# A change to a kernel

A Trainium2 kernel in Tile for eight cores. Each change is traced through the code before it is run; then its result is given, and at the end why.

## The inputs

From the reference program:

~~~python
D_MODEL = 1024
BATCH = 1
SEQ = 128
DEPTH = 2
DEC_BATCH = 1
DEC_SEQ = 512
PAST_LEN = 128
GRID_W = 64
SC_WIDTH = D_MODEL // 2
SC_KERNEL = 3
N_HEADS = 8
QK_DIM = 64
V_DIM = 2 * QK_DIM
ATTN_WIDTH = N_HEADS * V_DIM
CF_WIDTH = D_MODEL // 2
CF_KERNEL = 31
D_FF = 4 * D_MODEL
N_BRANCH = 3
Q_BLOCK = 128
ROPE_BASE = 10000.0
EPS = 1e-6
IN_SIZES = (SC_WIDTH, SC_WIDTH, SC_WIDTH,
            N_HEADS * 2 * QK_DIM, N_HEADS * 2 * QK_DIM, ATTN_WIDTH,
            2 * CF_WIDTH, D_MODEL, D_MODEL, D_MODEL)
IN_COLS = 3 * SC_WIDTH + 2 * N_HEADS * 2 * QK_DIM + ATTN_WIDTH + 2 * CF_WIDTH + N_BRANCH * D_MODEL
kernel_name = "hybrid_diff_flow_gated_branches_step"
_drawn_inputs = setup_float32
def setup_float32(seed: int = 0) -> dict:
    key = jax.random.key(0)
    ks = jax.random.split(key, 40)
    def nrm(i, shape, scale):
        return jax.random.normal(ks[i], shape, jnp.float32) * scale
    def gain(i, shape):
        return 1.0 + 0.05 * jax.random.normal(ks[i], shape, jnp.float32)
    D, L = D_MODEL, DEPTH
    return {
        "x_prompt": nrm(0, (BATCH, SEQ, D), 1.0),
        "x_sample": nrm(1, (DEC_BATCH, DEC_SEQ, D), 1.0),
        "cache_k": nrm(2, (DEC_BATCH, L, PAST_LEN, N_HEADS, 2, QK_DIM), 1.0),
        "cache_v": nrm(3, (DEC_BATCH, L, PAST_LEN, N_HEADS, V_DIM), 1.0),
        "c": nrm(4, (DEC_BATCH, D), 1.0),
        "c_ctx": nrm(5, (D,), 1.0),
        "w_mod": nrm(6, (L, D, 6 * D), 0.5 * D ** -0.5),
        "b_mod": nrm(7, (L, 6 * D), 0.02),
        "g_pre_mix": gain(8, (L, D)),
        "g_post_mix": gain(9, (L, D)),
        "g_pre_mlp": gain(10, (L, D)),
        "g_post_mlp": gain(11, (L, D)),
        "w_in": nrm(12, (L, D, IN_COLS), D ** -0.5),
        "sc_conv_w": nrm(13, (L, SC_KERNEL, SC_WIDTH), SC_KERNEL ** -0.5),
        "sc_w_out": nrm(14, (L, SC_WIDTH, D), SC_WIDTH ** -0.5),
        "lam_q1": nrm(15, (L, QK_DIM), 0.1),
        "lam_k1": nrm(16, (L, QK_DIM), 0.1),
        "lam_q2": nrm(17, (L, QK_DIM), 0.1),
        "lam_k2": nrm(18, (L, QK_DIM), 0.1),
        "subln_g": gain(19, (L, V_DIM)),
        "attn_w_out": nrm(20, (L, ATTN_WIDTH, D), ATTN_WIDTH ** -0.5),
        "cf_conv_w": nrm(21, (L, CF_KERNEL, CF_WIDTH), CF_KERNEL ** -0.5),
        "cf_conv_b": nrm(22, (L, CF_WIDTH), 0.02),
        "cf_ln_g": gain(23, (L, CF_WIDTH)),
        "cf_ln_b": nrm(24, (L, CF_WIDTH), 0.02),
        "cf_w_out": nrm(25, (L, CF_WIDTH, D), CF_WIDTH ** -0.5),
        "cf_b_out": nrm(26, (L, D), 0.02),
        "w_o": nrm(27, (L, D, D), D ** -0.5),
        "w_ff1": nrm(28, (L, D, D_FF), D ** -0.5),
        "w_ff2": nrm(29, (L, D_FF, D), D_FF ** -0.5),
    }
def setup_float32(seed=0):
    import zlib
    import numpy as np
    out = dict(_drawn_inputs(seed))
    spreads = {}
    factors = {'g_post_mlp': 3.016,
     'lam_q1': 7.766,
     'lam_k1': 8.0,
     'lam_q2': 26.003,
     'lam_k2': 6.938,
     'subln_g': 24.623,
     'cf_conv_b': 8.0,
     'cf_ln_g': 27.529,
     'cf_ln_b': 64.0,
     'cf_b_out': 47.271,
     'g_post_mix': 2.789}
    for name, (base, spread) in spreads.items():
        noise = np.random.default_rng([zlib.crc32(name.encode()), seed]).standard_normal(out[name].shape)
        drawn = base * np.exp(spread * noise) if base else spread * noise
        out[name] = __import__('jax').numpy.asarray(drawn.astype(out[name].dtype))
    for name, factor in factors.items():
        out[name] = (out[name] * factor).astype(out[name].dtype)
    return out
def setup_inputs():
    return {k: jnp.asarray(v).astype(jnp.bfloat16) for k, v in setup_float32(0).items()}
~~~

## The kernel

This version passes the check below. Parts that the changes do not touch are left out, as marked.

~~~python
import contextlib
import math
import ml_dtypes
import numpy as np
import concourse.bass as bass
from concourse import mybir
BF = mybir.dt.bfloat16
F32 = mybir.dt.float32
ACT = mybir.ActivationFunctionType
ALU = mybir.AluOpType
AX = mybir.AxisListType
ENG = mybir.EngineType
GROUPS = [list(range(8))]
EPS = 1e-6
def input_shard_spec():
    return {}
def _tables():
    pos = np.arange(512)
    row, col = pos // 64, pos % 64
    inv = 10000.0 ** (-np.arange(16, dtype=np.float64) / 16)
    cos = np.zeros((128, 512), np.float32)
    sin = np.zeros((128, 512), np.float32)
    perm = np.zeros((128, 128), np.float32)
    for p in range(128):
        r = p % 64
        ang = (row if r < 32 else col) * inv[r % 16]
        cos[p] = np.cos(ang)
        lo = (r % 32) < 16
        sin[p] = -np.sin(ang) if lo else np.sin(ang)
        perm[p + 16 if lo else p - 16, p] = 1.0
    ident = np.eye(128, dtype=np.float32)
    ident2 = np.concatenate([np.eye(64), np.eye(64)], 0).astype(np.float32)
    blk = np.kron(np.eye(2), np.ones((64, 64))).astype(np.float32) / 512
    return np.concatenate([ident, ident2, blk, perm, cos, sin], 1).astype(ml_dtypes.bfloat16)
def kernel(tc, ins, outs):
    with contextlib.ExitStack() as ctx:
        _body(tc, ins, outs, ctx)
def _body(tc, ins, outs, ctx):
# ... lines 39 to 44 left out
    ap_ = ctx.enter_context(tc.sbuf_pool(name="acts", bufs=1))
# ... lines 46 to 49 left out
    def bank(b, name, dtype=F32):
        return pP.tile([128, 512 if dtype == F32 else 1024], dtype, name=name, tag=f"b{b}{dtype}", offset=2048 * b)
    def bank2(b, name):
        return pP.tile([128, 1024], F32, name=name, tag=f"bb{b}", offset=2048 * b)
    turn = {"f": 0, "n": 0}
    def psF(name, dtype=F32):
        turn["f"] ^= 1
        return bank(6 + turn["f"], name, dtype)
    def pair(b, name):
        return [bank(b, name), bank(b + 1, name)]
    def mm(out, lhsT, rhs, start, stop):
        return nc.tensor.matmul(out, lhsT=lhsT, rhs=rhs, start=start, stop=stop)
    def half(t, h):
        return t[h][:, 0:320].rearrange("p (d t) -> p d t", t=80)
    def after(dma, inst):
        tc.add_manual_dep(dma.ins, inst.ins.name, mybir.DependencyInfo(mybir.DependencyClass.Sync, mybir.DependencyReason.DATA), reason="pace the loads")
    cst = cp.tile([128, 1472], BF, name="cst")
# ... lines 67 to 69 left out
    vec = cp.tile([80, 128], BF, name="vec")
    nc.sync.dma_start(out=vec[0:8, :], in_=ins["c"].rearrange("a (k p) -> (a k) p", p=128))
    nc.sync.dma_start(out=vec[8:16, :], in_=ins["c_ctx"].rearrange("(k p) -> k p", p=128))
    wm = ins["w_mod"]
    xo = ap_.tile([80, 1024], BF, name="xo")
    nc.sync.dma_start(out=xo[0:64, :], in_=ins["x_sample"][0][bass.ds(pid * 64, 64), :])
    nc.sync.dma_start(out=xo[64:80, :], in_=ins["x_prompt"][0][bass.ds(pid * 16, 16), :])
    wmA = wp_.tile([128, 8, 256], BF, name="wmA", tag="wattn")
    nc.sync.dma_start(out=wmA[:], in_=wm[0].rearrange("(k p) c -> p k c", p=128)[:, :, bass.ds(pid * 256, 256)])
    bm = cp.tile([96, 128], BF, name="bm")
    for i, n in enumerate(("g_pre_mix", "g_post_mix", "g_pre_mlp", "g_post_mlp")):
        nc.sync.dma_start(out=vec[16 + i * 16:32 + i * 16, :], in_=ins[n].rearrange("l (k p) -> (l k) p", p=128))
    nc.sync.dma_start(out=bm[:], in_=ins["b_mod"].rearrange("l (k p) -> (l k) p", p=128))
    lamv = cp.tile([1, 4, 128], BF, name="lamv")
    for i, n in enumerate(("lam_q1", "lam_k1", "lam_q2", "lam_k2")):
        g.dma_start(out=lamv[0:1, i, :], in_=ins[n].rearrange("(a l) d -> a (l d)", a=1))
    W = {}
    def kp(w):
        return w.rearrange("(k p) c -> p k c", p=128)
    def small_loads():
        for c0 in (0, 64):
            nc.sync.dma_start(out=sv[0:62, c0:c0 + 64], in_=ins["cf_conv_w"].rearrange("l t c -> (l t) c")[:, bass.ds(pid * 64, 64)])
            nc.sync.dma_start(out=sv[62:68, c0:c0 + 64], in_=ins["sc_conv_w"].rearrange("l t c -> (l t) c")[:, bass.ds(pid * 64, 64)])
            nc.sync.dma_start(out=sv[68:70, c0:c0 + 64], in_=ins["cf_conv_b"][:, bass.ds(pid * 64, 64)])
            nc.sync.dma_start(out=sv[70:86, c0:c0 + 64], in_=ins["cf_ln_g"].rearrange("l (r c) -> (l r) c", c=64))
            nc.sync.dma_start(out=sv[86:102, c0:c0 + 64], in_=ins["cf_ln_b"].rearrange("l (r c) -> (l r) c", c=64))
        nc.sync.dma_start(out=sv[102:104, :], in_=ins["subln_g"][:, :])
        nc.sync.dma_start(out=cfb[0:1, :, :], in_=ins["cf_b_out"].rearrange("(a l) d -> a l d", a=1))
        nc.sync.dma_start(out=cst[:, 448:1472], in_=table[:, 448:1472])
    def load_win(l, between=None):
        wi = kp(ins["w_in"][l])
        qkv = wp_.tile([128, 8, 3, 128], BF, name="wqkv")
        r = []
        for j, o in enumerate((1536, 2560, 3584)):
            r.append(nc.sync.dma_start(out=qkv[:, :, j, :], in_=wi[:, :, bass.ds(pid * 128 + o, 128)]))
            if j == 0 and between is not None:
                between()
        ct = wp_.tile([128, 8, 5, 64], BF, name="wct")
        for slot, off in ((3, 1024), (4, 5120), (1, 512), (2, 4608), (0, 0)):
            r.append(nc.sync.dma_start(out=ct[:, :, slot, :], in_=wi[:, :, bass.ds(pid * 64 + off, 64)]))
        gt = wp_.tile([128, 8, 384], BF, name="wgt")
        for i in range(3):
            r.append(nc.sync.dma_start(out=gt[:, :, i * 128:i * 128 + 128], in_=wi[:, :, bass.ds(pid * 128 + 5632 + i * 1024, 128)]))
        W["qkv"], W["ct"], W["gt"] = qkv, ct, gt
        return r
    def load_cache(l):
        ck = wp_.tile([128, 128], BF, name="ck")
        r = [nc.sync.dma_start(out=ck[:], in_=ins["cache_k"][0, l].rearrange("t h c d -> t (h c d)")[:, bass.ds(pid * 128, 128)])]
        vall = wp_.tile([128, 5, 128], BF, name="vall")
        r.append(nc.sync.dma_start(out=vall[:, 0, :], in_=ins["cache_v"][0, l].rearrange("t h e -> t (h e)")[:, bass.ds(pid * 128, 128)]))
        W["ck"], W["vall"] = ck, vall
        return r
    def load_mid(l):
        aw = wp_.tile([128, 8, 1024], BF, name="wattn")
        sc = wp_.tile([128, 4, 1024], BF, name="wsc")
        cf = wp_.tile([128, 4, 1024], BF, name="wcf")
        wo = wp_.tile([128, 8, 1024], BF, name="wo")
        r = [nc.sync.dma_start(out=aw[:], in_=kp(ins["attn_w_out"][l])),
             nc.sync.dma_start(out=sc[:], in_=kp(ins["sc_w_out"][l])),
             nc.sync.dma_start(out=cf[:], in_=kp(ins["cf_w_out"][l])),
             nc.sync.dma_start(out=wo[:], in_=kp(ins["w_o"][l]))]
        W["aw"], W["sc"], W["cf"], W["wo"] = aw, sc, cf, wo
        return r
    def load_ff(l):
        f1 = wp_.tile([128, 8, 512], BF, name="wff1")
        f2 = wp_.tile([128, 4, 1024], BF, name="wff2")
        r = [nc.sync.dma_start(out=f1[:], in_=kp(ins["w_ff1"][l])[:, :, bass.ds(pid * 512, 512)]),
             nc.sync.dma_start(out=f2[:], in_=kp(ins["w_ff2"][l][bass.ds(pid * 512, 512), :]))]
        W["f1"], W["f2"] = f1, f2
        return r
    def const(name, shape, val, dt=F32):
        t = cp.tile(shape, dt, name=name)
        v.memset(t[:], val)
        return t
    ones = const("ones", [128, 128], 1.0, BF)
    n1024 = const("n1024", [128, 1], 1.0 / 1024, BF)
# ... lines 146 to 151 left out
    cfs = cp.tile([128, 544], BF, name="cfs")
    cfp = cp.tile([128, 160], BF, name="cfp")
    scs = cp.tile([128, 516], BF, name="scs")
    scp = cp.tile([128, 132], BF, name="scp")
    sv = cp.tile([104, 128], BF, name="sv")
    cfb = cp.tile([128, 2, 1024], BF, name="cfb")
    for t in (cfs, cfp, scs, scp, sv, cfb):
        v.memset(t[:], 0.0)
    def warm(n, cols=512):
        t = psF("warm")
        for _ in range(n):
            mm(t[:, 0:cols], ones[:], warm_src[:, 0:cols], True, True)
    dum = sp.tile([128, 1], F32, name="dum")
# ... lines 165 to 167 left out
    cv = cp.tile([128, 16], F32, name="cv")
    v.tensor_copy(cv[:], pv[:, 0:16])
    cth = cp.tile([128, 16], F32, name="cth")
    s.activation(cth[:], cv[:], ACT.Tanh, scale=0.5)
    cT = cp.tile([128, 2, 8], BF, name="cT")
    csil = cp.tile([128, 16], F32, name="csil")
    v.scalar_tensor_tensor(csil[:], cth[:], 1.0, cv[:], ALU.add, ALU.mult)
    v.tensor_scalar(cT[:].rearrange("p a k -> p (a k)"), csil[:], 0.5, None, ALU.mult)
    def mod_mm(pm, w, t, t_out):
        for k in range(8):
            mm(pm[:, t_out * 2:t_out * 2 + 2], w[:, k, t * 128:t * 128 + 128], cT[:, :, k], k == 0, k == 7)
    def send(stream, ops, kind):
        res = []
        with tc.collective(replica_groups=GROUPS, shared_outs=[o for o, _, _ in ops], sems=len(ops), stream=stream) as cc:
            incs = []
            for i, (o, a, pat) in enumerate(ops):
                incs.append(cc.remote_dma_broadcast_einops(o, a, remote_sem=cc.sems[i], **{kind: pat}))
            for i, (o, a, pat) in enumerate(ops):
                res.append(cc.wait_inc(cc.sems[i], incs[i], acquire=[o]))
        return res
    xres = ap_.tile([128, 8, 80], F32, name="xres")
    for hf in range(2):
# ... lines 190 to 195 left out
    vT = cp.tile([128, 80], F32, name="vT")
    v.tensor_copy(vT[:], pv[:, 0:80])
    pm = psF("pmA")
    for t in range(2):
        mod_mm(pm, wmA, t, t)
    mownA = ap_.tile([128, 4], F32, name="mownA")
    mown_i = v.tensor_copy(mownA[:], pm[:, 0:4])
    pb = psF("pb", BF)
    nc.tensor.transpose(pb[:, 0:96], bm[:], ident[0:96, 0:96])
    bT = cp.tile([128, 2, 48], F32, name="bT")
    v.tensor_copy(bT[:].rearrange("p l k -> p (l k)"), pb[:, 0:96])
    mallA = ap_.tile([128, 8, 4], F32, name="mallA")
    send("m", [(mallA[:], mownA[:], "R p f -> S p R f")], "repeat")
    sqt = ap_.tile([128, 8, 80], BF, name="sqt")
    def stat_mm(pr, k0, k1):
        for k in range(k0, k1):
            mm(pr[0:80, 0:1], sqt[:, k, :], n1024[:], k == 0, k == 7)
    def rstd_a(pr, eps):
        va = sp.tile([80, 1], F32, name="va")
        v.tensor_scalar(va[:], pr[0:80, 0:1], eps, None, ALU.add)
        return va
    def rstd_b(pr, va):
        rs = sp.tile([80, 1], BF, name="rs")
        g.tensor_tensor(rs[:], va[:], mhalf[0:80, 0:1], ALU.pow)
        mm(pr[:, 128:208], rs[:].broadcast_to([80, 128]), ident[0:80, 0:80], True, True)
        rb = sp.tile([128, 80], BF, name="rb")
        s.activation(rb[:], pr[:, 128:208], ACT.Copy)
        return rb
    def bc(rb):
        return rb[:].unsqueeze(1).broadcast_to([128, 4, 80])
    def post_norm_add(pt, gain, eps, ready=None, out=None):
        pg = ap_.tile([128, 8, 80], BF, name="pg")
        pr = psF("pr")
# ... lines 229 to 248 left out
    def pre_norm(S, H):
        pr = psF("pr2")
        xS = ap_.tile([128, 8, 80], BF, name="xS")
# ... lines 252 to 256 left out
        if S is not None:
            for h in range(2):
                hs = slice(h * 4, h * 4 + 4)
                v.tensor_tensor(xS[:, hs], xres[:, hs], S[:, hs], ALU.mult)
        va = rstd_a(pr, EPS)
        if S is not None:
            warm(2)
        rb = rstd_b(pr, va)
        if S is not None:
            warm(6)
        return rb, xS
    def pre_out(rb, xS, H):
        out = []
        for h in range(2):
            hs = slice(h * 4, h * 4 + 4)
            ho = ap_.tile([128, 4, 80], BF, name="hown", tag=f"hown{h}")
            v.tensor_tensor(xS[:, hs], xS[:, hs], bc(rb), ALU.mult)
            i = v.tensor_tensor(ho[:], xS[:, hs], H[:, hs], ALU.add)
            out += [ho[:, 0:2, :], ho[:, 2:4, :]]
        return out, i
    def gather_h(hown, tag):
        hh = [ap_.tile([128, 2, 8, 2, 80], BF, name=f"{tag}{i}") for i in range(2)]
        send("h", [(hh[i // 2][:, i % 2], hown[i], "R p k j -> S p R k j") for i in range(4)], "repeat")
        return lambda k: hh[k // 4][:, (k % 4) // 2, :, k % 2, :]
    rb0, xS0 = pre_norm(None, None)
    MOD = [cp.tile([128, 48, 2], F32, name=f"mod{l}") for l in range(2)]
    DER = [cp.tile([128, 4, 8, 2], F32, name=f"der{l}") for l in range(2)]
    def bias_mod(eng, l, a, b, src):
        eng.tensor_tensor(MOD[l][:, a:b, :].rearrange("p (r t) c -> p r t c", r=8), src,
                          bT[:, l, a:b].rearrange("p (r t) -> p r t", r=8).unsqueeze(3).broadcast_to([128, 8, (b - a) // 8, 2]), ALU.add)
    def derive(eng, l, i):
        b, add = ((1, 1.0), (2, 0.0), (4, 1.0), (5, 0.0))[i]
        gv = vT[:, 16 + i * 16 + l * 8:16 + i * 16 + l * 8 + 8].unsqueeze(2).broadcast_to([128, 8, 2])
        eng.scalar_tensor_tensor(DER[l][:, i, :, :], MOD[l][:, b * 8:b * 8 + 8, :], add, gv, ALU.add, ALU.mult)
    EXP = {}
    def expand(eng, l, n, dep=None):
        m, d = MOD[l], DER[l]
        src = {"S1": d[:, 0], "G1": d[:, 1], "S2": d[:, 2], "G2": d[:, 3], "H1": m[:, 0:8], "H2": m[:, 24:32]}[n]
        t = ap_.tile([128, 8, 80], BF, name=f"x{n}", tag=f"x{n}")
        for j0, j1, c in ((0, 64, 0), (64, 80, 1)):
            o, a = t[:, :, j0:j1], src[:, :, c:c + 1].broadcast_to([128, 8, j1 - j0])
            i = eng.tensor_copy(o, a)
            if dep is not None:
                after(i, dep)
        EXP[n] = t
    bias_mod(v, 0, 0, 16, mallA[:].rearrange("p r (t c) -> p r t c", c=2))
    derive(v, 0, 0)
    expand(v, 0, "S1")
    expand(g, 0, "H1")
    for h in range(2):
        hs = slice(h * 4, h * 4 + 4)
        v.tensor_tensor(xS0[:, hs], xres[:, hs], EXP["S1"][:, hs], ALU.mult)
    hown, hown_i = pre_out(rb0, xS0, EXP["H1"])
    hh = gather_h(hown, "h")
    first_loads = load_win(0, lambda: small_loads())
    first_loads += load_cache(0)
    for dm in first_loads[1:3]:
        after(dm, mown_i)
    for dm in first_loads[3:]:
        after(dm, hown_i)
    wmB = []
    for i, (pool, tag) in enumerate(((ap_, "h20"), (ap_, "h21"), (wp_, "kva0"), (wp_, "kva1"), (wp_, "wmx"))):
        t = pool.tile([128, 8, 256], BF, name=f"wmB{i}", tag=tag)
        off = pid * 512 + 2048 + i * 256 if i < 2 else pid * 768 + (i - 2) * 256
        nc.sync.dma_start(out=t[:], in_=kp(wm[0 if i < 2 else 1])[:, :, bass.ds(off, 256)])
        wmB.append(t)
    load_mid(0)
    load_ff(0)
    CW, SW, LNG, LNB, SUBG, CVB = [], [], [], [], [], []
    nlam = cp.tile([128, 2], F32, name="nlam")
    pv2 = psF("pv3", BF)
    nc.tensor.transpose(pv2[:, 0:104], sv[:], ident[0:104, 0:104])
    svT = cp.tile([128, 104], F32, name="svT")
    v.tensor_copy(svT[:], pv2[:, 0:104])
    def setup_layer(l, dep=None):
        def dp(i):
            if dep is not None:
                after(i, dep)
        wpt = cp.tile([128, 32], BF, name=f"wpt{l}")
        dp(g.memset(wpt[:], 0.0))
        dp(g.tensor_scalar(wpt[64:128, 1:32], svT[64:128, l * 31:l * 31 + 31], 0.5, None, ALU.mult))
        dp(g.tensor_scalar(wpt[0:64, 0:31], svT[0:64, l * 31:l * 31 + 31], 0.5, None, ALU.mult))
        cw = cp.tile([128, 32, 64], BF, name=f"cw{l}")
        dp(g.tensor_tensor(cw[:], ident2.unsqueeze(1).broadcast_to([128, 32, 64]), wpt[:].unsqueeze(2).broadcast_to([128, 32, 64]), ALU.mult))
        CW.append(cw)
        sw = cp.tile([128, 2, 2, 64], BF, name=f"sw{l}")
        dp(g.memset(sw[:], 0.0))
        b0 = 62 + l * 3
        for (rows, i, b, tap) in ((64, 0, 0, 0), (0, 1, 0, 1), (64, 1, 0, 2), (0, 0, 1, 0), (64, 0, 1, 1), (0, 1, 1, 2)):
            dp(g.tensor_scalar(sw[rows:rows + 64, i, b, :], ident2[rows:rows + 64, :], svT[rows:rows + 64, b0 + tap:b0 + tap + 1], None, ALU.mult))
        SW.append(sw)
        CVB.append(svT[:, 68 + l:69 + l])
        lg = cp.tile([128, 2, 8], F32, name=f"lg{l}")
        dp(g.tensor_scalar(lg[:, 0, :], svT[:, 70 + l * 8:78 + l * 8], 0.5, None, ALU.mult))
        dp(g.tensor_scalar(lg[:, 1, :], svT[:, 86 + l * 8:94 + l * 8], 0.5, None, ALU.mult))
        LNG.append(lg[:, 0, :])
        LNB.append(lg[:, 1, :])
        sg = cp.tile([128, 1], F32, name=f"sg{l}")
        dp(g.tensor_scalar(sg[:], svT[:, 102 + l:103 + l], 1.0 - (0.8 - 0.6 * math.exp(-0.3 * l)), None, ALU.mult))
        SUBG.append(sg)
    def setup_lam():
        lpr = cp.tile([1, 2, 2, 64], F32, name="lpr")
        for i in range(2):
            v.tensor_tensor(lpr[0:1, i].rearrange("p l d -> p (l d)"), lamv[0:1, 2 * i, :], lamv[0:1, 2 * i + 1, :], ALU.mult)
        lsm = cp.tile([1, 4], F32, name="lsm")
        v.tensor_reduce(lsm[:], lpr[:].rearrange("p i l d -> p (i l) d"), AX.X, ALU.add)
        lex = cp.tile([1, 4], F32, name="lex")
        s.activation(lex[:], lsm[:], ACT.Exp)
        lng_ = cp.tile([1, 2], F32, name="lneg")
        v.tensor_tensor(lng_[:], lex[0:1, 2:4], lex[0:1, 0:2], ALU.subtract)
        for l in range(2):
            v.tensor_scalar(lng_[0:1, l:l + 1], lng_[0:1, l:l + 1], -(0.8 - 0.6 * math.exp(-0.3 * l)), None, ALU.add)
        pl = psF("pl")
        mm(pl[:, 0:2], ones32[0:1, :], lng_[:], True, True)
        v.tensor_copy(nlam[:], pl[:, 0:2])
    setup_layer(0)
    setup_lam()
    kvout = [ap_.tile([128, 2, 128], BF, name=f"kvout{l}") for l in range(2)]
    kva = [None, None]
    for l in range(2):
        qkv, ct, gt, vall, ck = W["qkv"], W["ct"], W["gt"], W["vall"], W["ck"]
        sndY = ap_.tile([128, 8, 80], BF, name="sndY")
        sndO = ap_.tile([128, 8, 80], BF, name="sndO")
        sndG = [ap_.tile([128, 8, 80], BF, name=f"sndG{i}") for i in range(3)]
        rcvY = ap_.tile([128, 8, 80], BF, name="rcvY")
        rcvO = ap_.tile([128, 8, 80], BF, name="rcvO")
        rcvG = [ap_.tile([128, 8, 80], BF, name=f"rcvG{i}") for i in range(3)]
        def pmm(dst, lhs, k, smp):
            j0, j1 = (0, 64) if smp else (64, 80)
            return mm(dst.rearrange("p (r j) -> p r j", r=8), lhs, hh(k)[:, :, j0:j1], k == 0, k == 7)
        pq = [pair(2 * j, n) for j, n in enumerate(("pq", "pk", "pvv"))]
        def qkv_part(j, k0, k1):
            for k in range(k0, k1):
                i = pmm(pq[j][0][:, 0:512], qkv[:, k, j, :], k, True)
            for k in range(k0, k1):
                pmm(pq[j][1][:, 0:128], qkv[:, k, j, :], k, False)
            return i
        for j in range(3):
            qkv_part(j, 0, 2)
        qT = ap_.tile([128, 640], BF, name="qT")
        kT = ap_.tile([128, 768], BF, name="kT")
        raw = [ap_.tile([128, 512], BF, name=f"raw{j}") for j in range(2)]
        rdst = ((qT, 0, 512, 0.125), (kT, 128, 640, 1.0))
        def rope_a(j):
            dst, so, po, sc = rdst[j]
            s.activation(raw[j][:], pq[j][0][:, 0:512], ACT.Copy, scale=sc)
            s.activation(dst[:, po:po + 128], pq[j][1][:, 0:128], ACT.Copy, scale=sc)
        def rope_b(j):
            dst, so, po, sc = rdst[j]
            pw = psF("pw")
            mm(pw[:, 0:512], perm, raw[j][:], True, True)
            t1 = ap_.tile([128, 512], BF, name="rt1")
            t2 = ap_.tile([128, 512], BF, name="rt2")
            v.tensor_tensor(t1[:], raw[j][:], cosT, ALU.mult)
            v.tensor_tensor(t2[:], pw[:, 0:512], sinT, ALU.mult)
            v.tensor_tensor(dst[:, so:so + 512], t1[:], t2[:], ALU.add)
        last_qkv = qkv_part(0, 2, 8)
        rope_a(0)
        qkv_part(1, 2, 8)
        rope_a(1)
        rope_b(0)
        qkv_part(2, 2, 8)
        vT_ = ap_.tile([128, 640], BF, name="vTs")
        s.activation(vT_[:, 0:512], pq[2][0][:, 0:512], ACT.Copy)
        s.activation(vT_[:, 512:640], pq[2][1][:, 0:128], ACT.Copy)
        rope_b(1)
        if l == 1:
            for d in load_mid(1) + load_ff(1):
                after(d, last_qkv)
            for n in ("G1", "S2", "H2", "G2"):
                expand(g, 1, n, last_qkv)
        xt = ap_.tile([128, 640], BF, name="xt")
        bgs = ap_.tile([128, 8, 40], BF, name="bgs")
        def fill_gen():
            w4 = lambda k: ct[:, k, 3:5, :].rearrange("p a c -> p (a c)")
            w2 = lambda k: ct[:, k, 1:3, :].rearrange("p a c -> p (a c)")
            for (smp, a, b, fs, sc_) in ((True, 0, 512, cfs, scs), (False, 512, 640, cfp, scp)):
                n = b - a
                step = 2 if smp else 8
                pt = psF("pxz")
                for k in range(8):
                    pmm(pt[:, 0:n], w4(k), k, smp)
                    if k % step == step - 1 and k < 7:
                        yield
                s.activation(xt[64:128, a:b], pt[64:128, 0:n], ACT.Tanh, scale=0.5)
                s.activation(xt[0:64, a:b], pt[0:64, 0:n], ACT.Copy)
                yield
                pt1 = psF("pca")
                for k in range(8):
                    pmm(pt1[:, 0:n], w2(k), k, smp)
                    if k % step == step - 1 and k < 7:
                        yield
                v.scalar_tensor_tensor(fs[64:128, 15:15 + n], xt[64:128, a:b], 1.0, pt1[64:128, 0:n], ALU.add, ALU.mult)
                v.tensor_tensor(sc_[0:64, 1:1 + n], xt[0:64, a:b], pt1[0:64, 0:n], ALU.mult)
                v.tensor_copy(fs[0:64, 14:14 + n], fs[64:128, 15:15 + n])
                g.tensor_copy(sc_[64:128, 0:n], sc_[0:64, 1:1 + n])
                yield
            pb_ = psF("pbg")
            for k in range(8):
                for b in range(2):
                    mm(pb_[b * 64:b * 64 + 64, 0:320].rearrange("p (r j) -> p r j", r=8), ct[:, k, 0, :],
                       hh(k).rearrange("p r (j two) -> p r j two", two=2)[:, :, :, 1 - b], k == 0, k == 7)
                if k % 2 == 1 and k < 7:
                    yield
            s.activation(bgs[:].rearrange("p r j -> p (r j)"), pb_[:, 0:320], ACT.Copy)
            yield
            pcv = psF("pcv")
            cw = CW[l][:].rearrange("p (i par) m -> p i (par m)", par=2)
            for i in range(16):
                mm(pcv[:, 0:256], cw[:, i, :], cfs[:, 2 * i:2 * i + 512].rearrange("p (n two) -> p n two", two=2)[:, :, 0], i == 0, i == 15)
                if i % 4 == 3:
                    yield
            for i in range(16):
                mm(pcv[:, 256:320], cw[:, i, :], cfp[:, 2 * i:2 * i + 128].rearrange("p (n two) -> p n two", two=2)[:, :, 0], i == 0, i == 15)
            s.activation(sndY[:, :, 0:32], pcv[:, 0:256].rearrange("p (r j) -> p r j", r=8), ACT.Identity, bias=CVB[l])
            s.activation(sndY[:, :, 32:40], pcv[:, 256:320].rearrange("p (r j) -> p r j", r=8), ACT.Identity, bias=CVB[l])
            psc = psF("psc")
            for (a, b, t) in ((0, 256, scs), (256, 320, scp)):
                n = b - a
                for i in range(2):
                    mm(psc[:, a:b], SW[l][:, i].rearrange("p a c -> p (a c)"), t[:, 2 * i:2 * i + 2 * n].rearrange("p (n two) -> p n two", two=2)[:, :, 0], i == 0, i == 1)
            v.tensor_tensor(sndY[:, :, 40:72], psc[:, 0:256].rearrange("p (r j) -> p r j", r=8), bgs[:, :, 0:32], ALU.mult)
            v.tensor_tensor(sndY[:, :, 72:80], psc[:, 256:320].rearrange("p (r j) -> p r j", r=8), bgs[:, :, 32:40], ALU.mult)
            state["y"] = send("y", [(rcvY[:], sndY[:], "R p S j -> S p R j")], "rearrange")
            yield
            if l == 0:
                pm = psF("pmB")
                for t in range(10):
                    mod_mm(pm, wmB[t // 2], t % 2, t)
                    if t % 2 == 1:
                        yield
                mownB = ap_.tile([128, 20], F32, name="mownB")
                v.tensor_copy(mownB[:], pm[:, 0:20])
                mallB = ap_.tile([128, 8, 20], F32, name="mallB")
                send("m", [(mallB[:], mownB[:], "R p f -> S p R f")], "repeat")
                yield
                yield
                yield
                bias_mod(v, 0, 16, 48, mallB[:, :, 0:8].rearrange("p r (t c) -> p r t c", c=2))
                bias_mod(v, 1, 0, 48, mallB[:, :, 8:20].rearrange("p r (t c) -> p r t c", c=2))
                for i in range(1, 4):
                    derive(v, 0, i)
                for i in range(4):
                    derive(v, 1, i)
            for t in (1, 0, 2):
                for hf in range(2):
                    pg = psF("pg")
                    for k in range(8):
                        mm(pg[:, 0:320].rearrange("p (r j) -> p r j", j=80), gt[:, k, t * 128:t * 128 + 128], hh(k)[:, hf * 4:hf * 4 + 4, :], k == 0, k == 7)
                        if k == 3:
                            yield
                    s.activation(sndG[t][:, hf * 4:hf * 4 + 4, :], pg[:, 0:320].rearrange("p (r j) -> p r j", j=80), ACT.Sigmoid)
                    if hf:
                        send(f"g{t}", [(rcvG[t][:], sndG[t][:], "R p S j -> S p R j")], "rearrange")
                    yield
        state = {}
        fg = fill_gen()
        def fill(n):
            for _ in range(n):
                if next(fg, "end") == "end":
                    return False
            return True
        fill(4)
        pt = bank(4, "pvt", BF)
        for i in range(5):
            nc.tensor.transpose(pt[:, i * 128:i * 128 + 128], vT_[:, i * 128:i * 128 + 128], ident)
# ... lines 523 to 528 left out
        PB = {}
        aT = ap_.tile([128, 5, 4, 128], BF, name="aT", tag="five")
        aTp = ap_.tile([128, 128], BF, name="aTp")
        on = ap_.tile([128, 5, 128], BF, name="on")
        exD = {}
        def scores(i):
            tiles = []
            for c in range(2):
                r0 = c * 64
                t = bank2(2 * c, "pS")
                if i < 4:
                    q0 = i * 128
                    mm(t[:, 0:512], qT[r0:r0 + 64, q0:q0 + 128], kT[r0:r0 + 64, 0:512], True, True)
                    mm(t[:, 512:640], qT[r0:r0 + 64, q0:q0 + 128], kT[r0:r0 + 64, 512:640], True, True)
                else:
                    mm(t[:, 0:128], qT[r0:r0 + 64, 512:640], kT[r0:r0 + 64, 640:768], True, True)
                nk = 640 if i < 4 else 128
                nm = sp.tile([128, 1], F32, name="nm")
                v.tensor_reduce(nm[:], t[:, 0:nk], AX.X, ALU.max, negate=True)
                tiles.append((t, nm, nk))
            return tiles
        def expo(i, c, tiles):
            t, nm, nk = tiles[c]
            e = ap_.tile([128, 640], BF, name="ex", tag=f"ex{i % 2}{c}")
            sm = sp.tile([128, 1], F32, name="sm")
            s.activation(e[:, 0:nk], t[:, 0:nk], ACT.Exp, bias=nm[:], accum_out=sm[:])
            rc = sp.tile([128, 1], F32, name="rc")
            v.reciprocal(rc[:], sm[:])
            d = sp.tile([128, 128], BF, name="dg")
            if c == 0:
                v.tensor_scalar(d[:], ident, rc[:], None, ALU.mult)
            else:
                v.tensor_scalar(d[:], ident, rc[:], nlam[:, l:l + 1], ALU.mult, ALU.mult)
            exD[i, c] = (e, d)
        def combine(i):
            nk = 5 if i < 4 else 1
            pc = bank(4, "pcmb")
            PB[i] = bank(5, "pob")
            for kt in (4, 0, 1, 2, 3)[:nk] if nk > 1 else (0,):
                for c in range(2):
                    e, d = exD[i, c]
                    dst = pc[:, kt * 128:kt * 128 + 128] if kt < 4 else PB[i][:, 0:128]
                    mm(dst, e[:, kt * 128:kt * 128 + 128], d[:], c == 0, c == 1)
            if i < 4:
                s.activation(aT[:, 4, i, :], PB[i][:, 0:128], ACT.Copy)
                s.activation(aT[:, 0:4, i, :], pc[:, 0:512].rearrange("p (k q) -> p k q", q=128), ACT.Copy)
            else:
                s.activation(aTp[:], pc[:, 0:128], ACT.Copy)
        def avmm(i):
            po = PB[i][:, 128:256]
            if i < 4:
                for kt in range(5):
                    mm(po, aT[:, kt, i, :], vall[:, kt, :], kt == 0, kt == 4)
            else:
                mm(po, aTp[:], kvout[l][:, 1, :], True, True)
            osq = sp.tile([128, 128], BF, name="osq")
            oss = sp.tile([128, 1], F32, name="oss")
            s.activation(osq[:], po, ACT.Square, accum_out=oss[:])
            oms = sp.tile([128, 1], F32, name="oms")
            v.tensor_scalar(oms[:], oss[:], 1.0 / 128, EPS, ALU.mult, ALU.add)
            ors = sp.tile([128, 1], F32, name="ors")
            g.tensor_tensor(ors[:], oms[:], mhalf[:, 0:1], ALU.pow)
            v.tensor_scalar(on[:, i, :], po, ors[:], None, ALU.mult)
        def o_out(i):
            pot = PB[i][:, 256:320].bitcast(BF)
            nc.tensor.transpose(pot, on[:, i, :], ident)
            if i < 4:
                v.tensor_scalar(sndO[:, 2 * i:2 * i + 2, 0:64], pot.rearrange("p (r j) -> p r j", r=2), SUBG[l][:], None, ALU.mult)
            else:
                v.tensor_scalar(sndO[:, :, 64:80], pot.rearrange("p (r j) -> p r j", r=8), SUBG[l][:], None, ALU.mult)
        zr, yr = rcvY[:, :, 0:40], rcvY[:, :, 40:80]
        zc = ap_.tile([128, 8, 40], F32, name="zc")
        zq = ap_.tile([128, 8, 40], BF, name="zq")
        yp = ap_.tile([128, 4, 80], BF, name="yp")
        zp = ap_.tile([128, 4, 80], BF, name="zp")
        zt = ap_.tile([128, 8, 40], BF, name="zt")
        def packed(t, par, b):
            return t[par * 64:par * 64 + 64, :, :].rearrange("p r (j two) -> p r j two", two=2)[:, :, :, 1 - b]
        def unpacked(t, par, b):
            return t[b * 64:b * 64 + 64].rearrange("p (r q) j -> p r q j", q=2)[:, :, par, :]
        def ln1():
            pz = state["pz"] = bank(0, "pz")
            for r in range(8):
                mm(pz[:, 0:40], blk, rcvY[:, r, 0:40], r == 0, r == 7)
            v.tensor_tensor(zc[:], zr, pz[:, 0:40].unsqueeze(1).broadcast_to([128, 8, 40]), ALU.subtract)
            s.activation(zq[:], zc[:], ACT.Square)
            for par in range(2):
                for b in range(2):
                    g.tensor_copy(packed(yp, par, b), unpacked(yr, par, b))
        def ln2():
            pz = state["pz"]
            for r in range(8):
                mm(pz[0:40, 64:66], zq[:, r, :], n512b[:], r == 0, r == 7)
            zva = sp.tile([40, 2], F32, name="zva")
            v.tensor_scalar(zva[:], pz[0:40, 64:66], EPS, None, ALU.add)
            zrs = state["zrs"] = sp.tile([40, 2], BF, name="zrs")
            i = g.tensor_tensor(zrs[:], zva[:], mhalf[0:40, :], ALU.pow)
            if l == 0:
                for n in ("G1", "S2", "H2", "G2"):
                    expand(g, 0, n, i)
                for n in ("S1", "H1"):
                    expand(g, 1, n, i)
        def ln3():
            pz, zrs = state["pz"], state["zrs"]
            for b in range(2):
                mm(pz[b * 64:b * 64 + 64, 128:168], zrs[:, b:b + 1].broadcast_to([40, 64]), ident[0:40, 0:40], True, True)
            v.tensor_tensor(zc[:], zc[:], pz[:, 128:168].unsqueeze(1).broadcast_to([128, 8, 40]), ALU.mult)
            v.tensor_tensor(zc[:], zc[:], LNG[l].unsqueeze(2).broadcast_to([128, 8, 40]), ALU.mult)
            v.tensor_tensor(zc[:], zc[:], LNB[l].unsqueeze(2).broadcast_to([128, 8, 40]), ALU.add)
        def ln4():
            s.activation(zt[:], zc[:], ACT.Tanh)
            for par in range(2):
                for b in range(2):
                    v.scalar_tensor_tensor(packed(zp, par, b), unpacked(zt, par, b), 1.0, unpacked(zc, par, b), ALU.add, ALU.mult)
        order = (4, 0, 1, 2, 3)
        nf = ((2, 2), (2, 2), (2, 2), (2, 2), (2, 2), (2, 2)) if l == 0 else ((2, 2), (2, 2), (2, 2), (2, 1), (2, 1), (2, 1))
        for n in range(6):
            if n >= 2:
                o_out(order[n - 2])
            if n < 5:
                tl = scores(order[n])
            if n >= 1:
                combine(order[n - 1])
            if n < 5:
                expo(order[n], 0, tl)
            fill(nf[n][0])
            if n >= 1:
                avmm(order[n - 1])
            if n < 5:
                expo(order[n], 1, tl)
            if n == 5:
                ln1()
            fill(nf[n][1])
        fill(1)
        o_out(order[4])
        send("o", [(rcvO[:], sndO[:], "R p S j -> S p R j")], "rearrange")
        ln2()
        fill(2)
        ln3()
        while fill(1):
            pass
        ln4()
        aw, sc, cf, wo = W["aw"], W["sc"], W["cf"], W["wo"]
        ya, yb, yc = pair(0, "ya"), pair(2, "yb"), pair(4, "yc")
        mt = ap_.tile([128, 3, 8, 80], BF, name="mt")
        def gate(gi, y, h):
            hs = slice(h * 4, h * 4 + 4)
            if gi == 2:
                v.tensor_tensor(mt[:, gi, hs], rcvG[gi][:, hs, :], half(y, h), ALU.mult)
            else:
                s.activation(mt[:, gi, hs], half(y, h), ACT.Copy)
                v.tensor_tensor(mt[:, gi, hs], rcvG[gi][:, hs, :], mt[:, gi, hs], ALU.mult)
# ... lines 681 to 686 left out
        for h in range(2):
            gate(1, yb, h)
        for h in range(2):
            gate(0, ya, h)
            hs = slice(h * 4, h * 4 + 4)
            v.tensor_tensor(mt[:, 1, hs], mt[:, 1, hs], mt[:, 0, hs], ALU.add)
        for d in range(8):
# ... lines 694 to 696 left out
            if d % 4 == 3:
                h = d // 4
                hs = slice(h * 4, h * 4 + 4)
                gate(2, yc, h)
                v.tensor_tensor(mt[:, 2, hs], mt[:, 2, hs], mt[:, 1, hs], ALU.add)
        pw = pair(2, "pwo")
        for kk in range(2):
            for d in range(8):
                for k in range(kk * 4, kk * 4 + 4):
                    mm(half(pw, d // 4)[:, d % 4, :], wo[:, k, d * 128:d * 128 + 128], mt[:, 2, k, :], k == 0 and d % 4 == 0, k == 7 and d % 4 == 3)
        post_norm_add(pw, EXP["G1"], EPS)
        rb, xS = pre_norm(EXP["S2"], EXP["H2"])
        hown, _ = pre_out(rb, xS, EXP["H2"])
        h2a = gather_h(hown, "h2")
        kva[l] = wp_.tile([128, 8, 2, 128], BF, name=f"kva{l}")
        send("k", [(kva[l][:], kvout[l][:], "R p f e -> S p R f e")], "repeat")
        nc.sync.dma_start(out=nck[0, l].rearrange("t h c d -> t h (c d)"), in_=kva[l][:, :, 0, :])
        nc.sync.dma_start(out=ncv[0, l], in_=kva[l][:, :, 1, :])
        f1, f2 = W["f1"], W["f2"]
        ft = ap_.tile([128, 4, 8, 80], BF, name="ft", tag="five")
        for fp in range(2):
            pf = [pair(0, "pf"), pair(4, "pf")] if fp == 0 else [pair(2, "pf"), pair(0, "pf")]
            for kh in range(2):
                for fi in range(2):
                    for hf in range(2):
# ... lines 722 to 724 left out
                        if kh == 1:
                            rl = ap_.tile([128, 4, 80], BF, name="rl", tag=f"rl{hf}")
# ... lines 727 to 732 left out
        fsnd2 = [ap_.tile([128, 2, 8, 2, 80], BF, name=f"fsnd{i}", tag=f"h2{i}") for i in range(2)]
        frcv2 = [ap_.tile([128, 2, 8, 2, 80], BF, name=f"frcv{i}", tag=f"h{i}") for i in range(2)]
# ... lines 735 to 753 left out
        def reduce_half(h):
            for p in (2 * h, 2 * h + 1):
                for r in range(8):
                    mm(half(pf, h)[:, (p % 2) * 2:(p % 2) * 2 + 2, :], ident, frcv[p][:, r], r == 0, r == 7)
        xb = ap_.tile([128, 8, 80], BF, name="xb", tag="xS") if l else None
# ... lines 759 to 765 left out
    yo = ap_.tile([80, 2, 512], BF, name="yo", tag="xo")
    yall = [wp_.tile([80, 8, 512], BF, name=f"yall{h}", tag=("wattn", "wo")[h]) for h in range(2)]
# ... lines 768 to 782 left out
~~~

## The check

Each version is built for the chip and then run in the instruction-level simulator with its race detector on. The run must end, and the outputs must be finite and agree with the reference within bounds. A version can fail by a data race, a semaphore race, a deadlock, NaN or inf, wrong values, a read of memory that it has not written, or a refusal by the build. The simulator fills memory that was never written with NaN and refuses most reads of bytes that still belong to an earlier tile. Tile gives a tile its slot at its first write; tiles of one tag take their slots in the order in which the code first writes them, while other ready work may be reordered; a deadlock over slots is found when the kernel is built. The race detector takes semaphore waits and drains, with what follows from them, as order. Queue order serves between TensorE's matmuls and transposes, except in the row-tile case below; on another engine it does not order a compute instruction's write after an earlier compute instruction's read, whatever the distance. It also counts as data races, when nothing orders them, two engines on one PSUM bank and 32-partition quadrant, reads included; two matmuls from different row tiles of one tiling mode into one bank and quadrant; and two Pool instructions in which different Q7 cores both read or both write the same 16 partitions, the cores being counted from each operand's start partition. A wait on an engine's compute instruction covers its earlier compute instructions. Most reads of SBUF or PSUM bytes last written under another tensor's name are refused, padding included.

## Change 1, to the kernel above

~~~diff
--- before.py
+++ after.py
@@ -53,7 +53,7 @@
         return pP.tile([128, 1024], F32, name=name, tag=f"bb{b}", offset=2048 * b)
     turn = {"f": 0, "n": 0}
     def psF(name, dtype=F32):
-        turn["f"] ^= 1
+        turn["f"] = 0 if turn["n"] else turn["f"] ^ 1
         return bank(6 + turn["f"], name, dtype)
     def pair(b, name):
         return [bank(b, name), bank(b + 1, name)]
@@ -102,7 +102,7 @@
         r = []
         for j, o in enumerate((1536, 2560, 3584)):
             r.append(nc.sync.dma_start(out=qkv[:, :, j, :], in_=wi[:, :, bass.ds(pid * 128 + o, 128)]))
-            if j == 0 and between is not None:
+            if j == 1 and between is not None:
                 between()
         ct = wp_.tile([128, 8, 5, 64], BF, name="wct")
         for slot, off in ((3, 1024), (4, 5120), (1, 512), (2, 4608), (0, 0)):
@@ -310,18 +310,16 @@
     hh = gather_h(hown, "h")
     first_loads = load_win(0, lambda: small_loads())
     first_loads += load_cache(0)
-    for dm in first_loads[1:3]:
-        after(dm, mown_i)
+    after(first_loads[2], mown_i)
     for dm in first_loads[3:]:
         after(dm, hown_i)
     wmB = []
     for i, (pool, tag) in enumerate(((ap_, "h20"), (ap_, "h21"), (wp_, "kva0"), (wp_, "kva1"), (wp_, "wmx"))):
         t = pool.tile([128, 8, 256], BF, name=f"wmB{i}", tag=tag)
         off = pid * 512 + 2048 + i * 256 if i < 2 else pid * 768 + (i - 2) * 256
-        nc.sync.dma_start(out=t[:], in_=kp(wm[0 if i < 2 else 1])[:, :, bass.ds(off, 256)])
+        after(nc.sync.dma_start(out=t[:], in_=kp(wm[0 if i < 2 else 1])[:, :, bass.ds(off, 256)]), hown_i)
         wmB.append(t)
-    load_mid(0)
-    load_ff(0)
+    mid_loads = load_mid(0)
     CW, SW, LNG, LNB, SUBG, CVB = [], [], [], [], [], []
     nlam = cp.tile([128, 2], F32, name="nlam")
     pv2 = psF("pv3", BF)
@@ -370,7 +368,6 @@
         mm(pl[:, 0:2], ones32[0:1, :], lng_[:], True, True)
         v.tensor_copy(nlam[:], pl[:, 0:2])
     setup_layer(0)
-    setup_lam()
     kvout = [ap_.tile([128, 2, 128], BF, name=f"kvout{l}") for l in range(2)]
     kva = [None, None]
     for l in range(2):
@@ -410,6 +407,8 @@
             v.tensor_tensor(t1[:], raw[j][:], cosT, ALU.mult)
             v.tensor_tensor(t2[:], pw[:, 0:512], sinT, ALU.mult)
             v.tensor_tensor(dst[:, so:so + 512], t1[:], t2[:], ALU.add)
+        if l == 0:
+            setup_lam()
         last_qkv = qkv_part(0, 2, 8)
         rope_a(0)
         qkv_part(1, 2, 8)
@@ -421,7 +420,8 @@
         s.activation(vT_[:, 512:640], pq[2][1][:, 0:128], ACT.Copy)
         rope_b(1)
         if l == 1:
-            for d in load_mid(1) + load_ff(1):
+            mid_loads = load_mid(1)
+            for d in mid_loads[:3]:
                 after(d, last_qkv)
             for n in ("G1", "S2", "H2", "G2"):
                 expand(g, 1, n, last_qkv)
@@ -460,6 +460,18 @@
                     yield
             s.activation(bgs[:].rearrange("p r j -> p (r j)"), pb_[:, 0:320], ACT.Copy)
             yield
+            if l == 0:
+                pm = psF("pmB")
+                for t in range(10):
+                    mod_mm(pm, wmB[t // 2], t % 2, t)
+                    if t % 2 == 1:
+                        yield
+                mownB = ap_.tile([128, 20], F32, name="mownB")
+                v.tensor_copy(mownB[:], pm[:, 0:20])
+                mallB = ap_.tile([128, 8, 20], F32, name="mallB")
+                send("m", [(mallB[:], mownB[:], "R p f -> S p R f")], "repeat")
+                state["mallB"] = mallB
+                yield
             pcv = psF("pcv")
             cw = CW[l][:].rearrange("p (i par) m -> p i (par m)", par=2)
             for i in range(16):
@@ -476,24 +488,13 @@
                 for i in range(2):
                     mm(psc[:, a:b], SW[l][:, i].rearrange("p a c -> p (a c)"), t[:, 2 * i:2 * i + 2 * n].rearrange("p (n two) -> p n two", two=2)[:, :, 0], i == 0, i == 1)
             v.tensor_tensor(sndY[:, :, 40:72], psc[:, 0:256].rearrange("p (r j) -> p r j", r=8), bgs[:, :, 0:32], ALU.mult)
-            v.tensor_tensor(sndY[:, :, 72:80], psc[:, 256:320].rearrange("p (r j) -> p r j", r=8), bgs[:, :, 32:40], ALU.mult)
+            i = v.tensor_tensor(sndY[:, :, 72:80], psc[:, 256:320].rearrange("p (r j) -> p r j", r=8), bgs[:, :, 32:40], ALU.mult)
+            after(mid_loads[3], i)
             state["y"] = send("y", [(rcvY[:], sndY[:], "R p S j -> S p R j")], "rearrange")
             yield
             if l == 0:
-                pm = psF("pmB")
-                for t in range(10):
-                    mod_mm(pm, wmB[t // 2], t % 2, t)
-                    if t % 2 == 1:
-                        yield
-                mownB = ap_.tile([128, 20], F32, name="mownB")
-                v.tensor_copy(mownB[:], pm[:, 0:20])
-                mallB = ap_.tile([128, 8, 20], F32, name="mallB")
-                send("m", [(mallB[:], mownB[:], "R p f -> S p R f")], "repeat")
-                yield
-                yield
-                yield
-                bias_mod(v, 0, 16, 48, mallB[:, :, 0:8].rearrange("p r (t c) -> p r t c", c=2))
-                bias_mod(v, 1, 0, 48, mallB[:, :, 8:20].rearrange("p r (t c) -> p r t c", c=2))
+                bias_mod(v, 0, 16, 48, state["mallB"][:, :, 0:8].rearrange("p r (t c) -> p r t c", c=2))
+                bias_mod(v, 1, 0, 48, state["mallB"][:, :, 8:20].rearrange("p r (t c) -> p r t c", c=2))
                 for i in range(1, 4):
                     derive(v, 0, i)
                 for i in range(4):
@@ -505,7 +506,8 @@
                         mm(pg[:, 0:320].rearrange("p (r j) -> p r j", j=80), gt[:, k, t * 128:t * 128 + 128], hh(k)[:, hf * 4:hf * 4 + 4, :], k == 0, k == 7)
                         if k == 3:
                             yield
-                    s.activation(sndG[t][:, hf * 4:hf * 4 + 4, :], pg[:, 0:320].rearrange("p (r j) -> p r j", j=80), ACT.Sigmoid)
+                    i = s.activation(sndG[t][:, hf * 4:hf * 4 + 4, :], pg[:, 0:320].rearrange("p (r j) -> p r j", j=80), ACT.Sigmoid)
+                    state["gate"] = i
                     if hf:
                         send(f"g{t}", [(rcvG[t][:], sndG[t][:], "R p S j -> S p R j")], "rearrange")
                     yield
@@ -574,8 +576,10 @@
                 s.activation(aT[:, 0:4, i, :], pc[:, 0:512].rearrange("p (k q) -> p k q", q=128), ACT.Copy)
             else:
                 s.activation(aTp[:], pc[:, 0:128], ACT.Copy)
+        PO = {}
         def avmm(i):
-            po = PB[i][:, 128:256]
+            PO[i] = bank(7, "po")
+            po = PO[i][:, 0:128]
             if i < 4:
                 for kt in range(5):
                     mm(po, aT[:, kt, i, :], vall[:, kt, :], kt == 0, kt == 4)
@@ -588,9 +592,11 @@
             v.tensor_scalar(oms[:], oss[:], 1.0 / 128, EPS, ALU.mult, ALU.add)
             ors = sp.tile([128, 1], F32, name="ors")
             g.tensor_tensor(ors[:], oms[:], mhalf[:, 0:1], ALU.pow)
+            return po, ors
+        def o_scale(i, po, ors):
             v.tensor_scalar(on[:, i, :], po, ors[:], None, ALU.mult)
         def o_out(i):
-            pot = PB[i][:, 256:320].bitcast(BF)
+            pot = PO[i][:, 128:192].bitcast(BF)
             nc.tensor.transpose(pot, on[:, i, :], ident)
             if i < 4:
                 v.tensor_scalar(sndO[:, 2 * i:2 * i + 2, 0:64], pot.rearrange("p (r j) -> p r j", r=2), SUBG[l][:], None, ALU.mult)
@@ -642,31 +648,37 @@
                     v.scalar_tensor_tensor(packed(zp, par, b), unpacked(zt, par, b), 1.0, unpacked(zc, par, b), ALU.add, ALU.mult)
         order = (4, 0, 1, 2, 3)
         nf = ((2, 2), (2, 2), (2, 2), (2, 2), (2, 2), (2, 2)) if l == 0 else ((2, 2), (2, 2), (2, 2), (2, 1), (2, 1), (2, 1))
+        turn["n"] = 1
         for n in range(6):
-            if n >= 2:
-                o_out(order[n - 2])
             if n < 5:
                 tl = scores(order[n])
             if n >= 1:
                 combine(order[n - 1])
             if n < 5:
                 expo(order[n], 0, tl)
+            if n >= 2:
+                o_out(order[n - 2])
             fill(nf[n][0])
             if n >= 1:
-                avmm(order[n - 1])
+                pr = avmm(order[n - 1])
             if n < 5:
                 expo(order[n], 1, tl)
+            if n >= 1:
+                o_scale(order[n - 1], *pr)
             if n == 5:
                 ln1()
             fill(nf[n][1])
         fill(1)
         o_out(order[4])
+        turn["n"] = 0
         send("o", [(rcvO[:], sndO[:], "R p S j -> S p R j")], "rearrange")
         ln2()
         fill(2)
         ln3()
         while fill(1):
             pass
+        for d in load_ff(l):
+            after(d, state["gate"])
         ln4()
         aw, sc, cf, wo = W["aw"], W["sc"], W["cf"], W["wo"]
         ya, yb, yc = pair(0, "ya"), pair(2, "yb"), pair(4, "yc")
~~~

### Trace

1. The diff, in order:
- `psF`: while `turn["n"]` is set, every call takes bank 6; otherwise banks 6 and 7 alternate.
- `load_win`: `between()` runs after the second qkv load.
- First loads: `first_loads[1]` loses its wait on `mown_i`; the five wmB loads wait for `hown_i`; `load_ff(0)` leaves its place; `load_mid(0)` is kept as `mid_loads`.
- `setup_lam()` moves into layer 0, after the three `qkv_part(j, 0, 2)` calls.
- Layer 1: three mid loads wait for `last_qkv`; `load_ff(1)` leaves.
- `fill_gen`: the pmB block and its "m" send move before `pcv`; `mallB` travels through `state`.
- `after(mid_loads[3], i)` makes the wo load wait for the last sndY write.
- `state["gate"]` keeps the last Sigmoid.
- `avmm` writes a new tile `PO[i]` in bank 7 (tag b7F32); `o_scale` is split off; `o_out` reads `PO[i][:, 128:192]`.
- Main loop: `turn["n"]` goes to 1 and back to 0; `o_out` moves after `expo(.., 0)`; `load_ff(l)` follows the last fill.

2. Is a fill tile live in bank 7 when `turn["n"] = 1` is set? `fill(4)` precedes it. For the sample pass `step = 2`, so pxz yields after k = 1, 3 and 5, then once after its two activations. Four calls finish pxz entirely. pca is taken at the fifth call, with the flag set, so it lies in bank 6. The same holds in layer 1, because `while fill(1)` has exhausted the earlier generator and a new one starts. Bank 7 has no unfinished fill tile there.

3. Can one bank serve all fill work? Inside the flag the generator takes pca, pxz, pca, pbg, pmB, pcv, psc and pg in turn. Each is read out before the next tile's first write: `s.activation(bgs...)`, `v.tensor_copy(mownB[:], pm[:, 0:20])`, the two sndY activations for pcv, and the two products for psc. Nothing else in the loop calls `psF`; `scores` uses `bank2(0)` and `bank2(2)`, `combine` banks 4 and 5, `ln1` bank 0. The release of each bank 6 tile therefore never depends on a later bank 6 tile, and no slot cycle follows.

4. PO lifetimes by hand, order (4, 0, 1, 2, 3). n=1: `avmm(4)` takes bank 7 and `o_scale(4)` reads it. n=2: `o_out(4)` transposes into it and reads it, then `avmm(0)` takes the next tile. n=5: `o_out(2)`, then `avmm(3)`, `o_scale(3)`, and after the loop `o_out(3)`. One tile is live at a time, and its last reader is traced before its successor's first write.

5. Could accesses inside PO collide? TensorE writes po, ScalarE reads it for Square, VectorE scales it, TensorE transposes into columns 128 to 191. The chain oss, oms, ors, `on[:, i, :]`, `pot` already orders these, all in one tile. The transpose clears the bank's written bits, but the po group has closed by then and nothing adds to it. The Trainium skill states that these bits are cleared without touching data. Columns 128:192 in fp32 bitcast to 128 bf16 columns, the transpose's width, in unit-step aligned pairs. The `ors` tile is read once by VectorE as a [128,1] fp32 scalar. All operands are legal.

6. What of `PB[4]`? `combine(4)` still calls `bank(5, "pob")`, yet its matmul goes to `pc` and nothing now writes or reads `PB[4]`. A slot is given at the first write, so this tile takes none; bank 5 goes from `pq[2][1]` to `PB[0]`. For i < 4 `PB[i][:, 0:128]` is written before the copy to aT. No unwritten read results. Unseen handling of an untouched tile is not counted as a fault.

7. When the flag drops, `turn["f"]` is 0, so the next psF takes bank 7. That is traced after `o_out(order[4])`, the last reader of PO. A generator tile still open in bank 6 completes before its next. `setup_lam`'s `pl` follows `pv3` with no psF between, as before, so the alternation there is unchanged, and `pq` occupies banks 0 to 5, apart from it. nlam is written before the first `expo(.., 1)`. lamv and ones32 have no later producer in the printed part.

8. The key count: is rcvY written before `ln1` now that pmB stands before it? Calls in layer 0: sample pxz 4, pca 4, prompt pxz 1 and pca 1, giving 10. pbg has three inner yields and one after bgs, giving 14. pmB yields at t = 1, 3, 5, 7, 9, giving 19, and the "m" send is call 20. pcv yields at i = 3, 7, 11, 15, giving 24. Call 25 finishes sndY and sends y. Calls available: 4 at first, 4 for each of n = 0..4, giving 24, then `fill(nf[5][0])` with 2, giving 26. `ln1()` follows those. The y send falls in call 25, one call early enough. Layer 1 needs call 19, and 4 + 4 + 4 + 4 + 3 + 3 + 2 = 24 are available by then.

9. mallB: sent and awaited at call 20, read in call 26 by `bias_mod`. `ln2` reads MOD and DER through `expand` after call 29 (26 + 2 + 1). These reads find their producers earlier in the trace. The removed spare yields carried only time, while `cc.wait_inc(..., acquire=[o])` remains the wait. Streams "m" and "y" differ and each keeps its order on every core.

10. Does the forward edge on wo make a cycle? The wo load is traced before `i`, the second bgs product. `i` needs psc, SW, bgs, the conv buffers, ct, hh, and through bank 6 the pmB work and thus wmB. All those loads precede wo in the layer 0 trace and wait only for `hown_i` or `mown_i`. None needs wo. The first use of wo is the `pw` pair, long after. In layer 1, wo's slot needs layer 0's `pw` matmuls, already traced. Even if the load sat blocked at the head of its queue, no later DMA on it feeds `i`: the "m" send is not an input of `i`, and pm is released by the copy to mownB. `add_manual_dep` names the instruction and is drawn at compile time, so the edge can point to later code. No cycle.

11. Are the ff weights there? `load_ff(l)` runs after the generator ends, where `state["gate"]` is the final Sigmoid, and sets `W["f1"]` and `W["f2"]` before `f1, f2 = W["f1"], W["f2"]`. Layer 1's load follows layer 0's reads. In load order, `first_loads` still holds qkv at 0 to 2, because `small_loads` adds nothing to `r`; index 1 merely loses pacing. sv is memset before those loads and transposed after them. wmB loads waiting on `hown_i` make no loop, since `pre_out` reads none of them.

12. `on`, `sp` and the ex tiles: `o_scale` follows `expo(.., 1)`, which uses tags sm, rc, dg and ex, so ors is not displaced. `on[:, i, :]` is written before its `o_out`. The Pool instructions are the same ones, with no new partition shift; SBUF gains no tile. Some lines of `post_norm_add` and `pre_norm` are left out; their psF tiles only alternate from a closed state.

13. Forecast: no fault is found in the printed lines. The riskiest access is `ln1`'s read of rcvY, closed by call 25 of 26; next is bank 7 shared by PO and psF, closed by `fill(4)` ending pxz. Residual doubt lies in the forward edge and the untouched `PB[4]`. The version should pass.

Verdict before the run: it passes the check (chance of passing: 84 in 100).

### Result

The version passed the check.

## Why change 1 passed

A near version deadlocked:

~~~text
concourse.bass_interp.DeadlockException: Deadlock detected!
Tile pg_2298 (needed by I-2299, InstMatmult from kernel.py::61) is waiting for a slot of tag 'b7dt.float32' of pool 'ps' (bufs=1); all of that tag's slots are held by po_2264.
If the tiles on a line above must be live at the same time, raise bufs= for their tag or give some of them another tag.
If tiles on the same bytes must be live at the same time, give one of them other bytes, for example with offset= or a larger ring window.
Core 0, ins I-2300, InstMatmult from kernel.py::61 deadlocked waiting for instruction I-2299, InstMatmult from kernel.py::61 to start in instruction I-2300
[cut]
~~~

From that version to this one:

~~~diff
--- before.py
+++ after.py
@@ -669,7 +669,7 @@
                 ln1()
             fill(nf[n][1])
-        turn["n"] = 0
         fill(1)
         o_out(order[4])
+        turn["n"] = 0
         send("o", [(rcvO[:], sndO[:], "R p S j -> S p R j")], "rearrange")
         ln2()
~~~

The weakest place is the hand-back of bank 7 after the loop. `po` of `avmm(3)` is in `bank(7, "po")` and stays live until `o_out(order[4])` transposes into it and reads it. In this version `turn["n"] = 0` follows that call, so the last `fill(1)` still gets bank 6.

The near version cleared the flag before `fill(1)`. `turn["f"]` was 0, so the next `psF` went to 1 and bank 7. By the call count this is layer 1: 4 + 12 + 3 + 3 + 3 = 25 calls precede `fill(1)`. Call 19 sends y, calls 20 to 23 run gate t = 1, 24 and 25 the first half of t = 0, and call 26 opens a new `pg`. In layer 0 that `fill(1)` is call 29, which only finishes a `pg` opened in call 28.

The message fits: `pg_2298` waits for tag `b7dt.float32`, `bufs=1`, held by `po_2264`. The release of `po` needs the transpose in `o_out`, which the code places behind `pg`'s matmuls on TensorE. The message names no layer, but the count leaves only layer 1, because layer 0's `fill(1)` calls no `psF`.

The deciding rule, from the message: a tag with one slot must be free before the next tile's first write. No program results, so nothing reaches a chip.

The trace in hindsight. The forecast was right. Step 7 decided it: the flag drops "after `o_out(order[4])`, the last reader of PO".

Step 13 gives only half the reason where it says bank 7 is "closed by `fill(4)` ending pxz". That closes only the entry to the flagged stretch; the exit is closed by `turn["n"] = 0` after `o_out(order[4])`. The same step ranks `ln1` above this place.

The counts of steps 8 and 9 hold: call 25 of 26 in layer 0, call 19 of 24 in layer 1, call 29 for layer 0's `fill(1)`. The pass settles step 6's untouched `PB[4]` and step 10's forward edge for the builder. Step 12's remark on `post_norm_add` and `pre_norm` rests partly on lines that are left out. Step 9 is false where it has `mallB` "awaited at call 20" and calls `cc.wait_inc` the wait: that call only declares the coming count and holds no engine, and it is the reads of `mallB` by `bias_mod` in call 26 that wait for it.

To carry over. When a flag steers a rotating PSUM allocator away from a one-slot bank, check in every layer that the flag is cleared only after the bank's last traced reader, counting which generator call opens the next tile.
